# A change to a kernel

A Trainium2 kernel in Tile. Each change is traced through the code before it is run; then its result is given, and at the end why.

## The inputs

From the reference program:

~~~python
D_MODEL = 1024
BATCH = 1
SEQ = 1024
DEPTH = 2
GRID_W = 64
CTX_LEN = 256
N_MIXERS = 2
N_A = (DEPTH + N_MIXERS - 1) // N_MIXERS
N_B = DEPTH // N_MIXERS
LAST_CTX_READER = (DEPTH - 1) - ((DEPTH - 1) % N_MIXERS)
ALPHA = (2 * DEPTH) ** 0.25
BETA = (8 * DEPTH) ** -0.25
GLA_HEADS = 4
GLA_DK = D_MODEL // 2
GLA_DV = D_MODEL
GLA_DK_HEAD = GLA_DK // GLA_HEADS
GLA_DV_HEAD = GLA_DV // GLA_HEADS
GLA_RANK = 16
GLA_GATE_NORM = 16.0
GLA_CHUNK = GRID_W
GLA_Q_SCALE = GLA_DK_HEAD ** -0.5
GLA_CTX_COLS = GLA_DK + GLA_DV + 2 * GLA_RANK
GLA_IN = GLA_CTX_COLS + GLA_DK + GLA_DV
GM_WIDTH = 3 * D_MODEL
GM_GROUPS = 4
GM_CHUNK = 128
GM_ROWS_PER_CHUNK = GM_CHUNK // GRID_W
FFN_HIDDEN = -(-8 * D_MODEL // (3 * 256)) * 256
kernel_name = 'hybrid_gla_gmlp_prefix_dit'
_drawn_inputs = setup_inputs
def setup_inputs(seed: int = 0) -> dict:
    key = jax.random.key(seed)
    ks = jax.random.split(key, 24)
    D = D_MODEL
    def nrm(k, shape, s):
        return jax.random.normal(k, shape, jnp.float32) * s
    return {
        'x': nrm(ks[0], (BATCH, SEQ, D), 1.0),
        'c': nrm(ks[1], (BATCH, D), 1.0),
        'ctx': nrm(ks[2], (BATCH, CTX_LEN, D), 1.0),
        'c_ctx': nrm(ks[3], (D,), 1.0),
        'mod_w': nrm(ks[4], (DEPTH, D, 6 * D), 0.5 * D ** -0.5),
        'mod_b': nrm(ks[5], (DEPTH, 6 * D), 0.02),
        'ln_g': 1.0 + nrm(ks[6], (DEPTH, 2, D), 0.02),
        'ln_b': nrm(ks[7], (DEPTH, 2, D), 0.02),
        'gla_w_in': nrm(ks[8], (N_A, D, GLA_IN), D ** -0.5),
        'gla_w_decay': nrm(ks[9], (N_A, 2, GLA_RANK, GLA_DK), GLA_RANK ** -0.5),
        'gla_b_decay': 1.0 + nrm(ks[10], (N_A, 2, GLA_DK), 0.1),
        'gla_norm_g': 1.0 + nrm(ks[11], (N_A, GLA_DV_HEAD), 0.02),
        'gla_w_out': nrm(ks[12], (N_A, GLA_DV, D), BETA * GLA_DV ** -0.5),
        'gm_w_in': nrm(ks[13], (N_B, D, 2 * GM_WIDTH), D ** -0.5),
        'gm_ln_g': 1.0 + nrm(ks[14], (N_B, GM_WIDTH), 0.02),
        'gm_ln_b': nrm(ks[15], (N_B, GM_WIDTH), 0.02),
        'gm_w_s': nrm(ks[16], (N_B, GM_GROUPS, GM_CHUNK, GM_CHUNK), GM_CHUNK ** -0.5),
        'gm_b_s': 1.0 + nrm(ks[17], (N_B, GM_CHUNK, GM_GROUPS), 0.02),
        'gm_w_out': nrm(ks[18], (N_B, GM_WIDTH, D), BETA * GM_WIDTH ** -0.5),
        'ffn_w_gate': nrm(ks[19], (DEPTH, D, FFN_HIDDEN), D ** -0.5),
        'ffn_w_up': nrm(ks[20], (DEPTH, D, FFN_HIDDEN), D ** -0.5),
        'ffn_w_down': nrm(ks[21], (DEPTH, FFN_HIDDEN, D), BETA * FFN_HIDDEN ** -0.5),
    }
def setup_inputs(seed=0):
    import zlib
    import numpy as np
    out = dict(_drawn_inputs(seed))
    spreads = {}
    factors = {'ctx': 6.738,
     'c_ctx': 8.0,
     'mod_b': 4.215,
     'gla_w_decay': 4.64,
     'gla_b_decay': 8.0,
     'gla_norm_g': 39.487,
     'gm_ln_g': 47.88,
     'gm_ln_b': 50.073,
     'gm_b_s': 51.106}
    for name, (base, spread) in spreads.items():
        noise = np.random.default_rng([zlib.crc32(name.encode()), seed]).standard_normal(out[name].shape)
        drawn = base * np.exp(spread * noise) if base else spread * noise
        out[name] = __import__('jax').numpy.asarray(drawn.astype(out[name].dtype))
    for name, factor in factors.items():
        out[name] = (out[name] * factor).astype(out[name].dtype)
    return out
~~~

## The kernel

This version passes the check below. Parts that the changes do not touch are left out, as marked.

~~~python
import math
from contextlib import ExitStack
import concourse.bass as bass
import concourse.tile as tile
from concourse import mybir
from concourse._compat import with_exitstack
F32 = mybir.dt.float32
F32R = mybir.dt.float32r
U32 = mybir.dt.uint32
NOSYNC = mybir.DependencyInfo(mybir.DependencyClass.NoSync, mybir.DependencyReason.DATA)
AF = mybir.ActivationFunctionType
ALU = mybir.AluOpType
P = 128
D = 1024
NF = D // P
T = 1024
NT = T // P
LC = 256
NH = 4
# ... lines 20 to 24 left out
HID = 2816
NHID = HID // P
GMW = 3072
NGM = GMW // P
# ... lines 29 to 38 left out
BG = 2
EARLY = 4
BGR = 2
FBG = 2
VDEL = 2
OPEN = 1
LATE = 2
# ... lines 46 to 54 stand in the diff
def backbone(
    ctx: ExitStack,
    tc: tile.TileContext,
    x, c, ctx_in, c_ctx, mod_w, mod_b, ln_g, ln_b,
    gla_w_in, gla_w_decay, gla_b_decay, gla_norm_g, gla_w_out,
    gm_w_in, gm_ln_g, gm_ln_b, gm_w_s, gm_b_s, gm_w_out,
    ffn_w_gate, ffn_w_up, ffn_w_down,
    cst, tri, msk,
    out,
):
    nc = tc.nc
    V = nc.vector
    S = nc.scalar
    G = nc.gpsimd
# ... lines 69 to 71 left out
    rp = ctx.enter_context(tc.tile_pool(name="rp", bufs=6))
# ... lines 73 to 81 left out
    def nm(s):
        cnt[0] += 1
        return f"{s}_{cnt[0]}"
    def R(shape=(P, D), dt=F32):
        return rp.tile(list(shape), dt, tag="r", name=nm("raw"))
    def W(shape, dt=F32R):
        return wp.tile(list(shape), dt, tag="w", name=nm("w"))
    def Z(shape=(P, D), dt=F32, name="z"):
        return zp.tile(list(shape), dt, tag="z", name=nm(name))
    def SS(shape=(P, 512), dt=F32, name="s"):
        return sp.tile(list(shape), dt, tag="s", name=nm(name))
    def KK(shape=(P, P), dt=F32, name="k"):
        return kp.tile(list(shape), dt, tag="k", name=nm(name))
    def TT(n=8, name="t"):
        return tpool.tile([P, n], F32, tag="t", name=nm(name))
    def PM(shape=(P, 512)):
        return pm.tile(list(shape), F32, tag="pm", name=nm("pm"))
    def PA(shape=(P, 512)):
        return pa.tile(list(shape), F32, tag="pa", name=nm("pa"))
    def f32(ap):
        return ap.bitcast(F32)
    def sub_lo(lo, src, hi):
        V.tensor_tensor(out=lo, in0=src, in1=f32(hi), op=ALU.subtract)
    def mm3(ps, lhs, rhs, first, last):
        nc.tensor.matmul(ps, lhsT=lhs[0], rhs=rhs[0], start=first, stop=False)
        nc.tensor.matmul(ps, lhsT=lhs[0], rhs=rhs[1], start=False, stop=False)
        nc.tensor.matmul(ps, lhsT=lhs[1], rhs=rhs[0], start=False, stop=last)
    def mmf(ps, lhsT, rhs, first=True, last=True):
        nc.tensor.matmul(ps, lhsT=lhsT, rhs=rhs, start=first, stop=last)
# ... lines 111 to 120 left out
    ident = cst_t[:, 0:P]
# ... lines 122 to 125 left out
    ps = PA()
    nc.tensor.transpose(ps[:, 0:34], vec0[0:34, :], ident[0:34, 0:34])
    S.activation(cols0[:, 0:16].rearrange("p (f w) -> p f w", w=2),
                 ps[:, 0:16].rearrange("p (w f) -> p f w", w=2), AF.Silu)
# ... lines 130 to 132 left out
    def ada_acc(i, n):
        acc = Z(name="ada")
        brow = R()
        nc.sync.dma_start(brow[0:1, :], mod_b[i:i + 1, n * D:(n + 1) * D])
        for kt in range(NF):
            sc = cols0[:, 2 * kt:2 * kt + 1]
            raw = R()
            nc.sync.dma_start(raw, mod_w[i, kt * P:(kt + 1) * P, n * D:(n + 1) * D])
            if kt == 0:
                V.tensor_scalar(acc, raw, sc, None, op0=ALU.mult)
                V.tensor_tensor(out=acc[0:1, :], in0=acc[0:1, :], in1=brow[0:1, :], op=ALU.add)
            else:
                V.scalar_tensor_tensor(acc, raw, sc, acc, op0=ALU.mult, op1=ALU.add)
            if kt < NF - 1:
                yield
        return acc
    box = {}
    pending = []
    def background(steps):
        for _ in range(steps):
            if not pending:
                return
            try:
                next(pending[0])
            except StopIteration:
                pending.pop(0)
    def ada_col(acc, dst):
        ps = PA()
        for f in range(NF):
            mmf(ps[:, f:f + 1], acc[:, f * P:(f + 1) * P], ones[:, 0:1])
        V.tensor_copy(dst, ps[:, 0:NF])
    def ada_row(key, i, n):
        acc = yield from ada_acc(i, n)
        d = dr.tile([1, D], F32, name="row_" + key)
        for hh in range(2):
            sl = slice(hh * 512, (hh + 1) * 512)
            ps = PA()
            mmf(ps, ones, acc[:, sl])
            row = SS(name="grow")
            S.copy(row[0:1, :], ps[0:1, :])
            nc.sync.dma_start(d[:, sl], row[0:1, :])
        box[key] = d[0, :]
        yield
    def col_tile(name):
        return cp.tile([P, NF], F32, name=name)
    def next_cols(key, i, s, li, n_sh, n_sc):
        Sc, Bc = col_tile("S" + key), col_tile("B" + key)
        ada_col((yield from ada_acc(li, n_sh)), Bc)
        yield
        ada_col((yield from ada_acc(li, n_sc)), Sc)
        V.tensor_scalar(Sc, Sc, 1.0, None, op0=ALU.add)
        t = TT(name="lb")
        o = 48 + (i * 2 + s) * 8
        V.tensor_tensor(out=t[:, 0:NF], in0=cols1[:, o:o + 8], in1=Sc, op=ALU.mult)
        V.tensor_tensor(out=Bc, in0=Bc, in1=t[:, 0:NF], op=ALU.add)
        V.scalar_tensor_tensor(Sc, Sc, -0.5, cols1[:, 32 + o:40 + o], op0=ALU.mult, op1=ALU.mult)
        box[key] = (Sc, Bc)
# ... lines 190 to 194 left out
        for kt in range(NF):
# ... lines 196 to 207 left out
        ps = PA((P, NF, 2))
# ... lines 209 to 222 left out
    ps = PA()
# ... lines 224 to 227 left out
    def make_a(src, Sc, Bc, dst, n):
        w = n * P
        for f in range(NF):
# ... lines 231 to 235 left out
            hi, lo = dst(f)
# ... lines 237 to 246 left out
    def a_dst2(tp):
        half, o = tp // 2, (tp % 2) * 256
        return lambda f: tuple(A[half][p][f // 2][:, f % 2, o:o + 256] for p in range(2))
    def load2(src, tp):
        ts = []
# ... lines 252 to 270 left out
    def w_col(w, c0):
        raw = R((P, NF, P))
        nc.sync.dma_start(raw, w[:, c0:c0 + P].rearrange("(k p) c -> p k c", p=P))
        hi, lo = W((P, NF, P)), W((P, NF, P))
# ... lines 275 to 277 left out
    def w_blk(w, c0):
        his, los = [], []
        for g in range(2):
# ... lines 281 to 283 left out
            hi, lo = W((P, 4, 256)), W((P, 4, 256))
# ... lines 285 to 289 left out
    def w_down(w, j, grow, after=None, early=False):
        raw = Z(name="wraw") if early else R()
        load = nc.sync.dma_start(raw, w[j * P:(j + 1) * P, :])
        if early:
            queue_after(load, after)
        G.tensor_tensor(out=raw, in0=raw, in1=grow, op=ALU.mult)
        hi, lo = Z(dt=F32R, name="wd"), Z(dt=F32R, name="wd") if early else W((P, D))
# ... lines 297 to 304 left out
        for kt in range(NF):
            mm3(ps, [w[0][:, kt, :], w[1][:, kt, :]], rhs(kt), kt == 0, kt == NF - 1)
    def proj_tok(ps, wb, lhs):
        for kt in range(NF):
# ... lines 309 to 332 left out
        tc.add_manual_dep(pre.ins, after.ins.name, NOSYNC, reason="table set")
# ... lines 334 to 338 left out
    raw = R((P, NF, 32))
# ... lines 340 to 348 left out
        V.tensor_tensor(out=dst[64:96, :], in0=ps[64:96, :], in1=f32(dst[64:96, :]), op=ALU.subtract)
# ... lines 350 to 353 left out
    for half in range(2):
        ps = PM()
# ... lines 356 to 373 left out
    raw = R()
# ... lines 375 to 381 left out
    KQ = {}
    def qk_proj(c0, scale, key, half, ctile=None):
        tiles = KQ.setdefault(key, [None] * 4)
        for q in range(2):
            tiles[half * 2 + q] = Z((P, NH, 256), name=key)
        for h in range(NH):
# ... lines 388 to 390 left out
            for q in range(2):
                dst = tiles[half * 2 + q][:, h, :]
                src = ps[:, q * 256:(q + 1) * 256]
# ... lines 394 to 403 left out
        for vb in range(NH):
# ... lines 405 to 426 left out
    for _ in qk_proj(0, 1.0, "k", 1, kc):
        background(BG)
    ps = PM((P, LC))
    proj_col(ps, wa_v, ac_rhs)
    stack(ASC, ps, LC)
    for _ in v_proj(1, True):
        background(BG)
    def gates(d, stk, o):
        ps = PM()
# ... lines 436 to 438 left out
        after_set(S.activation(u, u, AF.Exp, scale=-1.0), expln)
        S.activation(u, u, AF.Ln, bias=1.0)
        V.scalar_tensor_tensor(u, ps, 0.0, u, op0=ALU.min, op1=ALU.subtract)
        g = Z((P, 2, 512), F32R, "g")
        S.copy(g[:, 0, :], u)
        G.tensor_tensor(out=g[:, 1, :], in0=u, in1=f32(g[:, 0, :]), op=ALU.subtract)
        return g
    def cums(ps, g, h, tmat):
        nc.tensor.matmul(ps, lhsT=g[:, 0, h * P:(h + 1) * P], rhs=tmat, start=True, stop=False)
        nc.tensor.matmul(ps, lhsT=g[:, 1, h * P:(h + 1) * P], rhs=tmat, start=False, stop=True)
# ... lines 449 to 459 left out
    def back_step(t):
        def put(new):
            Sb[t - 1] = new
        def load():
            vt = Z(name="vt")
            nc.sync.dma_start(vt, v_d[t * P:(t + 1) * P, :])
            return lambda h: vt[:, h * 256:(h + 1) * 256]
        return dict(d=1, stk=AS, o=t * P, old=lambda: Sb[t], put=put, v=load,
                    k=lambda h0, h1: kq("k", t, h0, h1))
    def chain(steps):
        def decay(s):
            s["g"] = gates(s["d"], s["stk"], s["o"])
        def keys(s):
            tmat, s["e0"], s["dl"] = ((TFK, 2, 1), (TBK, 0, 128))[s["d"]]
            E = s["E"] = Z((P, 4, 256), name="E")
# ... lines 475 to 490 left out
        def state(s):
            old, new, E = s["old"](), Z((P, NH, 256), name="S"), s["E"]
# ... lines 493 to 512 left out
    def rstd(ss, n, scale, eps, sqrt=False):
        v = TT(name="var")[:, 0:n]
        V.tensor_scalar(v, ss, scale, eps, op0=ALU.mult, op1=ALU.add)
# ... lines 516 to 528 left out
        V.scalar_tensor_tensor(y, w, 3.0, y, op0=ALU.subtract, op1=ALU.mult)
# ... lines 530 to 540 left out
    def stage1(n):
# ... lines 542 to 547 left out
        E = W((P, 8, P), F32)
# ... lines 549 to 554 left out
        V.tensor_tensor(out=Q[:, 1:4:2, :], in0=E[:, 1:4:2, :], in1=kh.to_broadcast([P, 2, P]), op=ALU.mult)
        V.tensor_tensor(out=Q[:, 4:6, :], in0=E[:, 4:6, :], in1=qh.to_broadcast([P, 2, P]), op=ALU.mult)
        G.tensor_tensor(out=Q[:, 6:7, :], in0=E[:, 6:7, :], in1=kh, op=ALU.mult)
        heads[n] = {"E": E, "Q": Q}
    def stage2(n):
# ... lines 560 to 564 left out
        nc.tensor.transpose(px[:, 2, :], Q[:, 3, :], ident)
        X = hd["X"] = KK(name="X")
        V.tensor_tensor(out=X, in0=px[:, 0, :], in1=diag2, op=ALU.mult)
        V.copy_predicated(X, msk_t, px[:, 1, :])
        kT = hd["kT"] = KK(name="kT")
        S.copy(kT, px[:, 2, :])
    def stage3(n):
        t, h = divmod(n, NH)
        hd, tk = heads.pop(n), tok[t]
        St.setdefault(0, S_ctx[0])
        if h == 0:
            tk["ssq"] = TT(name="ssq")
            if t < NT - 1:
                St[t + 1] = Z((P, NH, 256), name="S")
        if h % 2 == 0:
            tk["po"] = PA((P, 2, 256))
# ... lines 581 to 586 left out
        if t < NT - 1:
            pst = PA((P, 256))
            mmf(pst, hd["kT"], vh)
            V.scalar_tensor_tensor(St[t + 1][:, h, :], St[t][:, h, :], hd["E"][:, 2, P - 1:P], pst,
                                   op0=ALU.mult, op1=ALU.add)
        junk = SS((P, 256), name="junk")
        S.activation(junk, oh, AF.Square, accum_out=tk["ssq"][:, h:h + 1])
# ... lines 594 to 599 left out
    def row_tile(src, scale, after=None):
        row = Z(name="row")
        if scale == 1.0:
            queue_after(nc.sync.dma_start(row, src.partition_broadcast(P)), after)
            return row
        raw = R()
        nc.sync.dma_start(raw, src.partition_broadcast(P))
        queue_after(S.activation(row, raw, AF.Copy, scale=scale), after)
        return row
    def og_weights(fs, early=False):
        return [w_down(gla_w_out[0], f, box["g1t"], None, early) for f in fs]
    def og_lhs(fs, hl):
        for f in fs:
            hl.append([Z((P, T), F32R, "ogT") for _ in range(2)])
        for half in range(2):
            for f, h in zip(fs, hl):
                ps = PM()
                for q in range(4):
                    nc.tensor.transpose(ps[:, q * P:(q + 1) * P], OG[half * 4 + q][:, f * P:(f + 1) * P], ident)
                sl = slice(half * 512, (half + 1) * 512)
                col = norm_col[:, f % 2:f % 2 + 1]
                S.activation(h[0][:, sl], ps, AF.Copy, scale=col)
                V.scalar_tensor_tensor(h[1][:, sl], ps, col, f32(h[0][:, sl]), op0=ALU.mult, op1=ALU.subtract)
                yield
    def og_ops(fs):
        hl = []
        wds = box["wd0"] if fs[0] == 0 else og_weights(fs)
        return (lambda j, t: [hl[j][p][:, t * P:(t + 1) * P] for p in range(2)], wds, fs[0] == 0), og_lhs(fs, hl)
    og = {}
    def forward():
        stage0(0)
        for n in range(NS + 2):
            if n == NS - FR:
                box["g1t"] = row_tile(box["g1"], 1.0)
                box["wd0"] = []
            if n + FB in (NS, NS + FS):
                box["wd0"] += og_weights([len(box["wd0"])], True)
            if n == NS - 1:
                og["first"], og["steps"] = og_ops(OGB[0])
            if n >= NS + 2 - len(OGB[0]):
                next(og["steps"])
# ... lines 641 to 652 left out
            yield
    steps = ([ctx_step(1, 0), ctx_step(1, 1), ctx_step(0, 0), ctx_step(0, 1)]
             + [back_step(t) for t in range(NT - 1, 0, -1)])
    slots = chain(steps)
    fwd = forward()
    done, item = 0, 0
    for work in (qk_proj(CTX_COLS, Q_SCALE, "q", 1), qk_proj(0, 1.0, "k", 0), v_proj(0, False),
                 qk_proj(CTX_COLS, Q_SCALE, "q", 0)):
        for _ in work:
# ... lines 662 to 665 left out
            if item > 20 - LEADF:
                next(fwd)
            while done < (len(steps) + 3) * item // 20:
                next(slots, None)
# ... lines 670 to 672 left out
    for _ in fwd:
        pass
    DT0, DT1, MT = PM, PA, PA
    def down_tok(t, lhs, wds):
        res = []
        for ch in range(2):
# ... lines 679 to 682 left out
            res.append(ps)
        return res
    def add_acc(acc, pss):
        for ch in range(2):
            sl = slice(ch * 512, (ch + 1) * 512)
            V.tensor_tensor(out=acc[:, sl], in0=acc[:, sl], in1=pss[ch], op=ALU.add)
    def stats_tok(acc):
        st = kp.tile([P, 2, 6], F32, tag="st", name=nm("st"))
        for ch in range(2):
            V.bn_stats(out=st[:, ch, :], in_=acc[:, ch * 512:(ch + 1) * 512])
# ... lines 693 to 751 stand in the diff
        yield split(a22)
# ... lines 753 to 858 stand in the diff
            mean, y = stats_tok(a)
            if t in NV:
                V.tensor_scalar(a, a, mean, y, op0=ALU.subtract, op1=ALU.mult)
                return
            my = TT(name="my")[:, 0:1]
            V.scalar_tensor_tensor(my, mean, -1.0, y, op0=ALU.mult, op1=ALU.mult)
# ... lines 865 to 871 stand in the diff
    def finish_out(after):
        grow, brow = row_tile(ln_g[1, 1], -0.5, after), row_tile(ln_b[1, 1], 1.0, after)
        def norm(a, t):
            mean, y = stats_tok(a)
            cuts = 2 if t == NT - 1 else 1
            for n in range(cuts):
                w = D // cuts
                sl = slice(n * w, (n + 1) * w)
                V.scalar_tensor_tensor(a[:, sl], a[:, sl], mean, grow[:, sl], op0=ALU.subtract, op1=ALU.mult)
                V.scalar_tensor_tensor(a[:, sl], a[:, sl], y, brow[:, sl], op0=ALU.mult, op1=ALU.add)
                nc.sync.dma_start(out[0, t * P:(t + 1) * P, sl], a[:, sl])
        return norm, lambda half: iter(())
    def last_block(run, js, finish, units):
        run(js, range(4), True)
        first = finish(0)
        for n, t in enumerate(range(4, NT)):
            next(first, None)
            if n == 0:
                next(units, None)
            run(js, [t], True)
        for _ in first:
# ... lines 893 to 900 stand in the diff
        for _ in units:
            pass
    def residual(i, s, xn_d):
        def start(after):
            grow = row_tile(ln_g[i, s], -0.5 * ALPHA, after)
            for t in range(NT):
                acc[t] = Z(name="acc")
                queue_after(nc.sync.dma_start(acc[t], xn_d[t * P:(t + 1) * P, :]), after)
                V.tensor_tensor(out=acc[t], in0=acc[t], in1=grow, op=ALU.mult)
            brow = row_tile(ln_b[i, s], ALPHA, after)
            return lambda t: G.tensor_tensor(out=acc[t], in0=acc[t], in1=brow, op=ALU.add)
        return start
    def out_product(n, hidden, w_out, gate, fin, after, start, units):
        grow, wds = box.pop("opened", None) or (row_tile(box[gate], 1.0, after), {})
        hT = {}
        def prep(js):
            for j in js:
                if j not in wds:
                    wds[j] = w_down(w_out, j, grow, after=after)
                hT[j] = hidden(j, after, js is blocks[-1])
        def run(js, ts, last=False):
# ... lines 922 to 926 left out
            for t in ts:
                add_acc(acc[t], down_tok(t, lhs, [wds[j] for j in js]))
                if last:
                    norm(acc[t], t)
        sizes = SIZES[gate]
        blocks = [list(range(sum(sizes[:b]), sum(sizes[:b + 1]))) for b in range(len(sizes))]
# ... lines 933 to 941 left out
        last_block(run, blocks[-1], finish, units)
    def loaded(src):
        def hidden(j, after, apart):
            raw = R()
            nc.sync.dma_start(raw, src[j * P:(j + 1) * P, :])
            if apart:
                hs = [Z((P, 2, 512), F32R, "hT") for _ in range(2)]
                for h in range(2):
                    sl = raw[:, h * 512:(h + 1) * 512]
                    queue_after(S.copy(hs[h][:, 0], sl), after)
                    sub_lo(hs[h][:, 1], sl, hs[h][:, 0])
                return None, None, hs
            hi, lo = [Z((P, T), F32R, "hT") for _ in range(2)]
            queue_after(S.copy(hi, raw), after)
            sub_lo(lo, raw, hi)
            return hi, lo
        return hidden
    xn1 = dr.tile([T, D], F32, name="xn1")
    norm, finish = finish_next(0, 0, "SB1", xn1, box["F"])
    def og_run(ops, ts, last=False):
        lhs, wds, first = ops
        for t in ts:
            pss = down_tok(t, lhs, wds)
            if first:
                xt = R()
                nc.sync.dma_start(xt, x[0, t * P:(t + 1) * P, :])
                acc[t] = Z(name="acc")
                for ch in range(2):
                    sl = slice(ch * 512, (ch + 1) * 512)
                    V.scalar_tensor_tensor(acc[t][:, sl], xt[:, sl], ALPHA, pss[ch], op0=ALU.mult, op1=ALU.add)
            else:
                add_acc(acc[t], pss)
            if last:
# ... lines 975 to 996 stand in the diff
    h0_d = dr.tile([HID, T], F32, name="h0_d")
    h1_d = dr.tile([HID, T], F32, name="h1_d")
    xn2 = dr.tile([T, D], F32, name="xn2")
    xn3 = dr.tile([T, D], F32, name="xn3")
    for _ in og["steps"]:
        pass
    op = og["first"]
    for fs in OGB[1:]:
        nxt, steps = og_ops(fs)
        for t in range(NT):
            og_run(op, [t])
            for _ in range(2 * (t + 1) * len(fs) // NT - 2 * t * len(fs) // NT):
                next(steps)
        op = nxt
    pending += later[EARLY:]
    last_block(og_run, op, finish, ffn_units(0, h0_d, FBG))
    background(99)
    gw_in = gm_w_in[0]
    gv_d = dr.tile([T, GMW], F32, name="gv_d")
# ... lines 1016 to 1047 stand in the diff
                    if w_ == 0:
                        S.activation(vt[:, :, 0, :], q3(xs[0][n]), AF.Gelu)
                        V.tensor_tensor(out=vt[:, :, 1, :], in0=q3(r["p1"][n]), in1=q3(xs[1][n]), op=ALU.add)
                        S.activation(vt[:, :, 1, :], vt[:, :, 1, :], AF.Gelu)
                    else:
# ... lines 1053 to 1059 stand in the diff
                        gv_d[t0 * P:(t0 + 2) * P, c0 - GMW:c0 - GMW + 512].rearrange("(q p) c -> p q c", p=P),
                        vt.rearrange("p q a c -> p q (a c)"))
# ... lines 1062 to 1068 stand in the diff
    nc.sync.dma_start(bs_col, gm_b_s[0])
    per_g = NGM // GMG
    gm, vhs = {}, {}
    def v_stats():
        for t in range(NT):
            V.bn_aggr(out=mv[:, t, :], in_=gst[:, t])
        V.tensor_scalar(gr[:, 0, :], rstd(mv[:, :, 1], NT, 1.0, LN_EPS, True), -0.5, None, op0=ALU.mult)
        V.scalar_tensor_tensor(gr[:, 1, :], mv[:, :, 0], -1.0, gr[:, 0, :], op0=ALU.mult, op1=ALU.mult)
    def spatial_load(g):
        raw = gm[g] = KK(name="gw")
        nc.sync.dma_start(raw, gm_w_s[0, g])
    def spatial_turn(g):
        ps = PA((P, P))
        nc.tensor.transpose(ps, gm[g], ident)
        wT, dg = KK(name="wT"), KK(name="dg")
        V.tensor_copy(wT, ps)
        V.tensor_scalar(dg, ident, bs_col[:, g:g + 1], None, op0=ALU.mult)
        gm[g] = [wT, dg]
    def spatial_rows(g):
        wT, dg = gm[g]
        ps = PA((P, 2, P))
        mmf(ps[:, 0, :], ones, wT)
        mmf(ps[:, 1, :], ones, dg)
        rows = [KK(name="rows") for _ in range(2)]
# ... lines 1093 to 1095 left out
    def v_load(ct):
        vh = vhs[ct] = Z((P, NT, P))
        nc.sync.dma_start(vh, gv_d[:, ct * P:(ct + 1) * P].rearrange("(t p) c -> p t c", p=P))
    def v_norm(ct):
        vh = vhs[ct]
        for t in range(NT):
            S.activation(vh[:, t, :], vh[:, t, :], AF.Identity, scale=gr[:, 0, t:t + 1], bias=gr[:, 1, t:t + 1])
    def ready(u, g):
        if g is not None:
            spatial_turn(g)
        v_norm(2 * u)
        yield
        if g is not None:
            spatial_rows(g)
        v_norm(2 * u + 1)
        yield
        if u == GMW // 256 - 1:
            grow = row_tile(box["g3"], 1.0)
            box["opened"] = grow, {j: w_down(gm_w_out[0], j, grow) for j in range(OPEN)}
    def v_mix(ct, gu):
        wT, rs, rb = gm[ct // per_g]
        vh = vhs.pop(ct)
        bias = KK(name="bias")
        V.scalar_tensor_tensor(bias, rs, cols1[:, 24 + ct:25 + ct], rb,
                               op0=ALU.mult, op1=ALU.add)
        for half in range(2):
            pv = PA((P, 4, P))
            for q in range(4):
                mmf(pv[:, q, :], vh[:, half * 4 + q, :], wT)
            s = SS((P, 4, P), name="sv")
            V.scalar_tensor_tensor(s, pv, cols1[:, ct:ct + 1],
                                   bias.unsqueeze(1).to_broadcast([P, 4, P]), op0=ALU.mult, op1=ALU.add)
            sl = slice(half * 512, (half + 1) * 512)
            G.tensor_tensor(out=gu[:, sl], in0=gu[:, sl], in1=s.rearrange("p a c -> p (a c)"), op=ALU.mult)
    def v_next(u):
        if u == GMW // 256:
            return
        g = 2 * u // per_g if u == 0 else (2 * u + 2) // per_g
        g = g if g not in gm and g < GMG else None
        v_load(2 * u)
        v_load(2 * u + 1)
        if g is not None:
            spatial_load(g)
        slow.extend([VDEL, ready(u, g), 2])
# ... lines 1140 to 1160 stand in the diff
        'gm_w_out', 'ffn_w_gate', 'ffn_w_up', 'ffn_w_down']
_OUTS = [((1, T, D), 'float32')]
def _consts():
    import numpy as np
    i = np.arange(P)
    eye = np.eye(P, dtype=np.float32)
    cst = np.concatenate([eye, 1.0 + eye, np.ones((P, P), np.float32)], 1).astype(np.float32)
# ... lines 1168 to 1178 left out
def kernel(**inputs):
# ... lines 1180 to 1182 left out
    from concourse import mybir as _mybir
    from concourse.bass_utils import run_bass_kernel_spmd as _run
# ... lines 1185 to 1188 left out
    for name, a in given.items():
        a = _np.ascontiguousarray(a)
        arrays[f"in_{name}_dram"] = a
        args.append(nc.dram_tensor(f"in_{name}_dram", a.shape, _mybir.dt.from_np(a.dtype), kind="ExternalInput").ap())
    for i, (shape, dtype) in enumerate(_OUTS):
        dt = _mybir.dt.from_np(_np.dtype(dtype))
        args.append(nc.dram_tensor(f"out_{i}_dram", shape, dt, kind="ExternalOutput").ap())
# ... lines 1196 to 1199 left out
~~~

## The check

Each version is built for the chip and then run in the instruction-level simulator with its race detector on. The run must end, and the outputs must be finite and agree with the reference within bounds. A version can fail by a data race, a semaphore race, a deadlock, NaN or inf, wrong values, a read of memory that it has not written, or a refusal by the build. The simulator fills memory that was never written with NaN and refuses most reads of bytes that still belong to an earlier tile. Tile gives a tile its slot at its first write; tiles of one tag take their slots in the order in which the code first writes them, while other ready work may be reordered; a deadlock over slots is found when the kernel is built.

## Change 1, to the kernel above

~~~diff
--- before.py
+++ after.py
@@ -46,9 +46,10 @@
 LATES = (2, 0)
 LEADF = 2
 AHEAD = 17
-LEAD = 2
-GAP = 2
-DELAY = 4
+LEAD = 3
+LEADV = 2
+GAP = 1
+DELAY = 2
 OGB = [[0, 1], [2, 3], [4, 5, 6, 7]]
 SIZES = {"g2": [3] * 5 + [2, 5], "g3": [3] * 5 + [2, 2, 5], "g4": [3] * 5 + [2, 5]}
 @with_exitstack
@@ -693,59 +694,80 @@
         mv = TT(name="mv")
         V.bn_aggr(out=mv[:, 0:2], in_=st)
         return mv[:, 0:1], rstd(mv[:, 1:2], 1, 1.0, LN_EPS, True)
-    TI = {"T2": (0, 0), "T1": (0, 1), "T3": (1, 0), "T4": (1, 1)}
-    TB = [None, None]
-    def make_t(src, Sc, Bc, half):
-        b11 = [Z((P, 4, 256), F32R, "b11") for _ in range(2)]
-        b2 = [[Z((P, 2, 512), F32R, "b2") for _ in range(2)] for _ in range(2)]
-        tt = [[[Z((P, 2, 2, 256), F32R, "tt") for _ in range(2)] for _ in range(2)] for _ in range(2)]
-        TB[half] = (b11, b2, tt)
+    TB, KR = {}, {}
+    def new_op(name):
+        TB[name] = [[Z((P, 2, 512), F32R, "t" + name.lower()) for _ in range(2)] for _ in range(2)]
+    def turned(src, f):
+        ps = MT()
+        for t in range(4):
+            nc.tensor.transpose(ps[:, t * P:(t + 1) * P], src[t][:, f * P:(f + 1) * P], ident)
+        return ps
+    def make_first(src, Sc, Bc):
+        for g, name in enumerate(("B11", "B21")):
+            new_op(name)
+            KR[g] = [Z((P, 2, 512), F32, "kr") for _ in range(2)]
+            for f in range(4):
+                ff = g * 4 + f
+                S.activation(KR[g][f // 2][:, f % 2, :], turned(src, ff), AF.Identity,
+                             scale=Sc[:, ff:ff + 1], bias=Bc[:, ff:ff + 1])
+                if f % 2:
+                    hi, lo = [TB[name][p][f // 2] for p in range(2)]
+                    S.copy(hi, KR[g][f // 2])
+                    V.tensor_tensor(out=lo, in0=KR[g][f // 2], in1=f32(hi), op=ALU.subtract)
+                    yield
+    def make_second(src, Sc, Bc):
+        for name in ("T1", "T2", "T3", "B22", "T4"):
+            TB[name] = [[None] * 2 for _ in range(2)]
         for f in range(4):
             bs = []
             for g in range(2):
                 ff = g * 4 + f
-                ps = MT()
-                for t in range(4):
-                    nc.tensor.transpose(ps[:, t * P:(t + 1) * P], src[t][:, ff * P:(ff + 1) * P], ident)
                 bv = SS(name="bv")
-                S.activation(bv, ps, AF.Identity, scale=Sc[:, ff:ff + 1], bias=Bc[:, ff:ff + 1])
+                S.activation(bv, turned(src, ff), AF.Identity, scale=Sc[:, ff:ff + 1], bias=Bc[:, ff:ff + 1])
                 bs.append(bv)
             k1, k2 = bs
-            ta, tb = SS((P, 2, 256), name="ta"), SS((P, 2, 256), name="tb")
-            V.tensor_tensor(out=ta[:, 1, :], in0=k1[:, 256:512], in1=k1[:, 0:256], op=ALU.subtract)
-            V.tensor_tensor(out=tb[:, 0, :], in0=k2[:, 256:512], in1=k1[:, 256:512], op=ALU.subtract)
-            V.tensor_tensor(out=ta[:, 0, :], in0=k2[:, 256:512], in1=ta[:, 1, :], op=ALU.subtract)
-            V.tensor_tensor(out=tb[:, 1, :], in0=k2[:, 0:256], in1=ta[:, 0, :], op=ALU.subtract)
-            def split(dst, v, e):
-                S.copy(dst[0], v)
-                e.tensor_tensor(out=dst[1], in0=v, in1=f32(dst[0]), op=ALU.subtract)
-            fo = f % 2
-            split([b[:, f, :] for b in b11], k1[:, 0:256], G)
-            split([b2[p][f // 2][:, fo, :] for p in range(2)], k2, G)
-            split([tt[p][0][f // 2][:, :, fo, :] for p in range(2)], ta, V)
-            split([tt[p][1][f // 2][:, :, fo, :] for p in range(2)], tb, V)
+            o1, o2 = [KR[g][f // 2][:, f % 2, :] for g in range(2)]
+            t1, t2, t3 = [SS(name=n) for n in ("ta", "tb", "tc")]
+            sub = ALU.subtract
+            def split(name, v, e):
+                for p in range(2):
+                    if f % 2 == 0:
+                        TB[name][p][f // 2] = Z((P, 2, 512), F32R, "t" + name.lower())
+                hi, lo = [TB[name][p][f // 2][:, f % 2, :] for p in range(2)]
+                S.copy(hi, v)
+                e.tensor_tensor(out=lo, in0=v, in1=f32(hi), op=sub)
+            V.tensor_tensor(out=t1, in0=k1, in1=o1, op=sub)
+            V.tensor_tensor(out=t2, in0=k2, in1=t1, op=sub)
+            split("T2", t2, V)
+            split("T1", t1, V)
+            V.tensor_tensor(out=t3, in0=k2, in1=k1, op=sub)
+            V.tensor_tensor(out=t2, in0=o2, in1=t2, op=sub)
+            split("T3", t3, G)
+            split("B22", k2, G)
+            split("T4", t2, V)
             yield
-    def t_op(i, kt, half, p):
-        b11, b2, tt = TB[half]
-        if i == "B11":
-            return b11[p][:, kt, :]
-        if i in ("B21", "B22"):
-            o = 0 if i == "B21" else 256
-            return b2[p][kt // 2][:, kt % 2, o:o + 256]
-        m, w = TI[i]
-        return tt[p][m][kt // 2][:, w, kt % 2, :]
-    PROD = [("A11", "B11", 0), ("S2", "T2", 1), ("S1", "T1", 2), ("A12", "B21", 0),
-            ("S3", "T3", 1), ("S4", "B22", 2), ("A22", "T4", 1)]
-    def w_ops(blk, split):
-        a11, a12, a21, a22, s3 = blk
+    def t_op(i, kt, p):
+        return TB[i][p][kt // 2][:, kt % 2, :]
+    P1, P2 = ("A11", "B11", 0), ("A12", "B21", 0)
+    P3, P4 = ("S4", "B22", 2), ("A22", "T4", 1)
+    P5, P6, P7 = ("S1", "T1", 2), ("S2", "T2", 1), ("S3", "T3", 1)
+    PROD = [P1, P6, P5, P2, P7, P3, P4]
+    REST = [P6, P5, P7, P3, P4]
+    def w_ops(first, second, s3, split, lead):
+        a11, a12 = first()
         sub, add = ALU.subtract, ALU.add
         yield split(a11)
+        if lead:
+            yield split(a12)
+        a21, a22 = second()
+        s3 = s3()
         G.tensor_tensor(out=s3, in0=a11, in1=a21, op=sub)
         V.tensor_tensor(out=a21, in0=a21, in1=a22, op=add)
         V.tensor_tensor(out=a11, in0=a21, in1=a11, op=sub)
         yield split(a11)
         yield split(a21)
-        yield split(a12)
+        if not lead:
+            yield split(a12)
         G.tensor_tensor(out=a12, in0=a12, in1=a11, op=sub)
         yield split(s3)
         yield split(a12)
@@ -753,106 +775,111 @@
     slow = []
     def hp():
         return tc.high_priority(30)
-    def run_units(units):
-        ops = list(units[0][0]())
+    def step():
+        if slow:
+            slow[0] -= 1
+            if slow[0] < 0:
+                slow[0] = slow[2] - 1
+                if next(slow[1], 1) == 1:
+                    slow.clear()
+    def run_units(units, lead):
+        gens = [u[0](True) for u in units[:lead]] or [units[0][0](False)]
+        rs, xss = [{} for _ in units], [{} for _ in units]
+        def prod(n, p, op):
+            _, product, acc_of, _ = units[n]
+            xs, r = xss[n], rs[n]
+            new = p[2] not in xs
+            if new:
+                xs[p[2]] = acc_of(p[2])
+            product(xs[p[2]], op, p[1], new)
+            step()
+            def piece(k):
+                r[k] = [SS(name=k) for _ in xs[p[2]]]
+                return zip(r[k], xs[p[2]])
+            with hp():
+                if p is P1:
+                    for d, q in piece("p1"):
+                        box["p1"] = S.copy(d, q)
+                elif p is P6 or p is P7:
+                    for (d, q), b in zip(piece("u2" if p is P6 else "u3"), r["p1"]):
+                        V.tensor_tensor(out=d, in0=b, in1=q, op=ALU.add)
+                elif p is P5:
+                    for d, q in piece("e"):
+                        S.copy(d, q)
+        ops = [next(g) for g in gens]
         yield
-        for n, (_, product, accs, hs, use) in enumerate(units):
-            nxt = units[n + 1][0]() if n + 1 < len(units) else None
-            xs = accs()
-            x1, x2, x3 = xs
-            r, new, spare = {}, [], []
-            def piece(k, like):
-                if hs is None or len(hs) == 2:
-                    r[k] = [SS(name=k) for _ in like]
-                else:
-                    if not spare:
-                        t = SS(name=k)
-                        spare.extend([t[:, 256:512], t[:, 0:256]])
-                    r[k] = [spare.pop()]
-                return zip(r[k], like)
-            for m, (_, i, x) in enumerate(PROD):
-                product(xs[x], ops[m], i, m < 3)
-                if slow:
-                    slow[0] -= 1
-                    if slow[0] < 0:
-                        slow[0] = slow[2] - 1
-                        if next(slow[1], 1) == 1:
-                            slow.clear()
-                with hp():
-                    if m == 0:
-                        for d, q in piece("p1", x1):
-                            box["p0"], box["p1"] = box.get("p1"), S.copy(d, cut(q, hs))
-                    elif m == 1 or m == 4:
-                        for (d, q), p in zip(piece("u2" if m == 1 else "u3", x2), r["p1"]):
-                            V.tensor_tensor(out=d, in0=p, in1=cut(q, hs), op=ALU.add)
-                    elif m == 2:
-                        for d, q in piece("e", x3):
-                            S.copy(d, cut(q, hs))
-                if nxt is not None:
-                    new.append(next(nxt))
-            ops = new
-            use(xs, r)
+        if lead:
+            nxt = []
+            for n in range(lead):
+                prod(n, P1, ops[n])
+                nxt.append(next(gens[n]))
+            for n in range(lead):
+                prod(n, P2, nxt[n])
+            ops = []
             yield
-    def cut(t, hs):
-        if hs is None or len(hs) == 2:
-            return t
-        return t[:, hs[0] * 256:hs[0] * 256 + 256]
-    def unit_col(w, c0, hs, use):
-        def operands():
+        gen = gens[0]
+        for n, (_, _, _, use) in enumerate(units):
+            follow = None
+            if n + 1 < len(units):
+                follow = gens[n + 1] if n + 1 < lead else units[n + 1][0](False)
+            new = []
+            for m, p in enumerate(REST if n < lead else PROD):
+                while len(ops) <= m:
+                    ops.append(next(gen))
+                prod(n, p, ops[m])
+                if follow is not None and (n + 1 >= lead or m < 5):
+                    new.append(next(follow))
+            ops, gen = new, follow
+            use(xss[n], rs[n])
+            yield
+    def unit_col(w, c0, use):
+        def operands(lead):
             raws = []
-            for g in range(2):
-                raw = R((P, 4, 256))
-                nc.sync.dma_start(
-                    raw, w[g * 512:(g + 1) * 512, c0:c0 + 256].rearrange("(k p) c -> p k c", p=P))
-                raws.append(raw)
-            s3 = SS((P, 4, P), name="s3")
-            return w_ops((raws[0][:, :, 0:P], raws[1][:, :, 0:P], raws[0][:, :, P:256], raws[1][:, :, P:256], s3),
-                         split)
+            def load():
+                for g in range(2):
+                    raw = R((P, 4, 256))
+                    nc.sync.dma_start(
+                        raw, w[g * 512:(g + 1) * 512, c0:c0 + 256].rearrange("(k p) c -> p k c", p=P))
+                    raws.append(raw)
+                return [raw[:, :, 0:P] for raw in raws]
+            return w_ops(load, lambda: [raw[:, :, P:256] for raw in raws], lambda: SS((P, 4, P), name="s3"),
+                         split, lead)
         def split(src):
             op = W((P, 2, 4, P))
             S.copy(op[:, 0], src)
             sub_lo(op[:, 1], src, op[:, 0])
             return op
         def product(ps, op, i, first):
-            for h in hs:
-                o = ps[0][:, h * 256:(h + 1) * 256]
-                for kt in range(4):
-                    for n, (a, b) in enumerate(((0, 0), (0, 1), (1, 0))):
-                        nc.tensor.matmul(o, lhsT=op[:, a, kt, :], rhs=t_op(i, kt, h, b),
-                                         start=first and h == hs[0] and kt == 0 and n == 0, stop=kt == 3 and n == 2,
-                                         skip_group_check=True)
-        return operands, product, lambda: ([PM()], [PM()], [PA()]), hs, use
-    def halves(t, hs, w):
-        return t.rearrange("p (h w t) -> p h w t", h=len(hs), w=2)[:, :, w, :]
-    def h3(t, hs):
-        return cut(t, hs).rearrange("p (h t) -> p h t", t=256)
-    def r3(t):
-        return t.rearrange("p (h t) -> p h t", t=256)
-    def act_blocks(func, ga, gb, xs, r, hs):
-        S.activation(halves(ga, hs, 0), h3(xs[0][0], hs), func)
-        V.tensor_tensor(out=halves(gb, hs, 0), in0=r3(r["p1"][0]), in1=h3(xs[1][0], hs), op=ALU.add)
-        last = G.tensor_tensor(out=halves(gb, hs, 1), in0=r3(r["u3"][0]), in1=r3(r["e"][0]), op=ALU.add)
-        V.tensor_tensor(out=halves(ga, hs, 1), in0=r3(r["u2"][0]), in1=h3(xs[2][0], hs), op=ALU.add)
-        S.activation(halves(ga, hs, 1), halves(ga, hs, 1), func)
+            for kt in range(4):
+                for n, (a, b) in enumerate(((0, 0), (0, 1), (1, 0))):
+                    nc.tensor.matmul(ps[0], lhsT=op[:, a, kt, :], rhs=t_op(i, kt, b),
+                                     start=first and kt == 0 and n == 0, stop=kt == 3 and n == 2,
+                                     skip_group_check=True)
+        return operands, product, lambda x: [(PM, PM, PA)[x]()], use
+    def half(t, w):
+        return t[:, w * 512:(w + 1) * 512]
+    def act_blocks(func, ga, gb, xs, r):
+        S.activation(half(ga, 0), xs[0][0], func)
+        V.tensor_tensor(out=half(gb, 0), in0=r["p1"][0], in1=xs[1][0], op=ALU.add)
+        last = G.tensor_tensor(out=half(gb, 1), in0=r["u3"][0], in1=r["e"][0], op=ALU.add)
+        V.tensor_tensor(out=half(ga, 1), in0=r["u2"][0], in1=xs[2][0], op=ALU.add)
+        S.activation(half(ga, 1), half(ga, 1), func)
         S.activation(gb, gb, func)
         return last
-    def mul_blocks(ga, gb, xs, r, hs):
+    def mul_blocks(ga, gb, xs, r):
         def mul(e, dst, in1):
             e.tensor_tensor(out=dst, in0=dst, in1=in1, op=ALU.mult)
-        mul(V, halves(ga, hs, 0), h3(xs[0][0], hs))
+        mul(V, half(ga, 0), xs[0][0])
         for k, x, g, w in (("p1", 1, gb, 0), ("u2", 2, ga, 1)):
             t = r[k][0]
-            V.tensor_tensor(out=t, in0=t, in1=cut(xs[x][0], hs), op=ALU.add)
-            mul(V, halves(g, hs, w), r3(t))
+            V.tensor_tensor(out=t, in0=t, in1=xs[x][0], op=ALU.add)
+            mul(V, half(g, w), t)
         t = r["u3"][0]
         G.tensor_tensor(out=t, in0=t, in1=r["e"][0], op=ALU.add)
-        mul(G, halves(gb, hs, 1), r3(t))
-    def store_rows(dst, c0, ga, gb, hs):
-        sl = slice(hs[0] * 512, (hs[-1] + 1) * 512)
-        nc.sync.dma_start(dst[c0:c0 + P, sl], ga)
-        nc.sync.dma_start(dst[c0 + P:c0 + 2 * P, sl], gb)
-    def unit_order(n):
-        return [(0, [0]), (0, [1])] + [(u, [0, 1]) for u in range(1, n)]
+        mul(G, half(gb, 1), t)
+    def store_rows(dst, c0, ga, gb):
+        nc.sync.dma_start(dst[c0:c0 + P, :], ga)
+        nc.sync.dma_start(dst[c0 + P:c0 + 2 * P, :], gb)
     acc = [None] * NT
     def finish_next(i, s, key, xn_d, after):
         def norm(a, t):
@@ -865,7 +892,7 @@
             S.activation(a, a, AF.Identity, scale=y, bias=my)
         def finish(half):
             ts = range(half * 4, half * 4 + 4)
-            yield from make_t([acc[t] for t in ts], *box[key], half)
+            yield from (make_first, make_second)[half]([acc[t] for t in ts], *box[key])
             for t in ts:
                 nc.sync.dma_start(xn_d[t * P:(t + 1) * P, :], acc[t])
         return norm, finish
@@ -893,8 +920,7 @@
             pass
         second = finish(1)
         slow.extend([DELAY, second, GAP])
-        for _ in range(box["lead"]):
-            next(units, None)
+        next(units, None)
         slow.clear()
         for _ in second:
             pass
@@ -975,22 +1001,18 @@
                 norm(acc[t], t)
     def ffn_units(i, h_d, steps):
         tiles = {}
-        def gate(u, hs):
+        def gate(u):
             def use(xs, r):
-                if len(hs) == 1:
-                    tiles[u] = [SS(name="gate"), SS(name="gate")]
-                else:
-                    tiles[u] = [Z(name="gate"), Z(name="gate")]
-                box["last"] = act_blocks(AF.Silu, *tiles[u], xs, r, hs)
-            return unit_col(ffn_w_gate[i], u * 256, hs, use)
-        def up(u, hs):
+                tiles[u] = [Z(name="gate"), Z(name="gate")]
+                box["last"] = act_blocks(AF.Silu, *tiles[u], xs, r)
+            return unit_col(ffn_w_gate[i], u * 256, use)
+        def up(u):
             def use(xs, r):
-                mul_blocks(*tiles[u], xs, r, hs)
-                store_rows(h_d, u * 256, *tiles[u], hs)
+                mul_blocks(*tiles[u], xs, r)
+                store_rows(h_d, u * 256, *tiles[u])
                 background(steps)
-            return unit_col(ffn_w_up[i], u * 256, hs, use)
-        box["lead"] = LEAD
-        return run_units([k(u, hs) for u, hs in unit_order(HID // 256) for k in (gate, up)])
+            return unit_col(ffn_w_up[i], u * 256, use)
+        return run_units([k(u) for u in range(HID // 256) for k in (gate, up)], LEAD)
     def ffn_down(i, h_d, key, ln, xn_d, fin, units):
         out_product(NHID, loaded(h_d), ffn_w_down[i], key, fin, box["last"],
                     residual(*ln, xn_d), units)
@@ -1016,32 +1038,30 @@
     gu_d = dr.tile([GMW, T], F32, name="gu_d")
     NVB = GMW // 512
     gst = cp.tile([P, NT, NVB, 6], F32, name="gst")
-    def unit_tok(w, c0, vb, hs):
+    def unit_tok(w, c0, vb):
         def load(g, o):
             raw = R((P, 4, 256))
             nc.sync.dma_start(raw, w[g * 512:(g + 1) * 512, c0 + o:c0 + o + 256].rearrange("(k p) c -> p k c", p=P))
             return raw
-        def operands():
-            return w_ops((load(0, 0), load(1, 0), load(0, 256), load(1, 256), Z((P, 4, 256), name="s3")), split)
+        def operands(lead):
+            return w_ops(lambda: [load(0, 0), load(1, 0)], lambda: [load(0, 256), load(1, 256)],
+                         lambda: Z((P, 4, 256), name="s3"), split, lead)
         def split(src):
             hi, lo = W((P, 4, 256)), W((P, 4, 256))
             S.copy(hi, src)
             sub_lo(lo, src, hi)
             return hi, lo
         def product(ps, op, i, first):
-            for hi_, h in enumerate(hs):
+            for h in range(2):
                 for q in range(2):
-                    o = ps[hi_][:, q * 256:(q + 1) * 256]
+                    o, t = ps[h][:, q * 256:(q + 1) * 256], h * 2 + q
                     for kt in range(4):
                         for n, (a, b) in enumerate(((0, 0), (0, 1), (1, 0))):
-                            nc.tensor.matmul(o, lhsT=t_op(i, kt, h, b)[:, q * P:(q + 1) * P], rhs=op[a][:, kt, :],
+                            nc.tensor.matmul(o, lhsT=t_op(i, kt, b)[:, t * P:(t + 1) * P], rhs=op[a][:, kt, :],
                                              start=first and q == 0 and kt == 0 and n == 0, stop=kt == 3 and n == 2,
                                              skip_group_check=True)
-        nh = len(hs)
-        def accs():
-            return [PM() for _ in range(nh)], [PM() for _ in range(nh)], [PA() for _ in range(nh)]
         def use(xs, r):
-            for n, h in enumerate(hs):
+            for n in range(2):
                 for w_ in range(2):
                     vt = Z((P, 2, 2, 256), name="gv")
                     q3 = lambda t: t.rearrange("p (s c) -> p s c", s=2)
@@ -1053,7 +1073,7 @@
                         V.tensor_tensor(out=vt[:, :, 0, :], in0=q3(r["u2"][n]), in1=q3(xs[2][n]), op=ALU.add)
                         G.tensor_tensor(out=vt[:, :, 1, :], in0=q3(r["u3"][n]), in1=q3(r["e"][n]), op=ALU.add)
                         S.activation(vt, vt, AF.Gelu)
-                    t0 = h * 4 + w_ * 2
+                    t0 = w_ * 4 + n * 2
                     for q in range(2):
                         V.bn_stats(out=gst[:, t0 + q, vb, :], in_=vt[:, q].rearrange("p a c -> p (a c)"))
                     nc.sync.dma_start(
@@ -1062,7 +1082,8 @@
             if vb == NVB - 1:
                 v_stats()
                 v_next(0)
-        return operands, product, accs, None, use
+        x1 = PA if vb == 0 else PM
+        return operands, product, lambda x: [(PM, x1, PA)[x]() for _ in range(2)], use
     mv = cp.tile([P, NT, 2], F32, name="gmv")
     gr = cp.tile([P, 2, NT], F32, name="grs")
     bs_col = cp.tile([P, GMG], F32, name="bs_col")
@@ -1140,21 +1161,18 @@
     def unit_u(u):
         def use(xs, r):
             ga, gb = Z(name="gu"), Z(name="gu")
-            box["last"] = act_blocks(AF.Gelu, ga, gb, xs, r, [0, 1])
+            box["last"] = act_blocks(AF.Gelu, ga, gb, xs, r)
             v_mix(2 * u, ga)
             v_mix(2 * u + 1, gb)
-            store_rows(gu_d, u * 256, ga, gb, [0, 1])
+            store_rows(gu_d, u * 256, ga, gb)
             v_next(u + 1)
-        return unit_col(gw_in, u * 256, [0, 1], use)
+        return unit_col(gw_in, u * 256, use)
     def gm_units():
-        box["lead"] = 1
-        return run_units([unit_tok(gw_in, GMW + vb * 512, vb, hs)
-                          for vb, hs in [(0, [0]), (0, [1])] + [(b, [0, 1]) for b in range(1, NVB)]]
-                         + [unit_u(u) for u in range(GMW // 256)])
+        return run_units([unit_tok(gw_in, GMW + vb * 512, vb) for vb in range(NVB)]
+                         + [unit_u(u) for u in range(GMW // 256)], LEADV)
     ffn_down(0, h0_d, "g2", (0, 0), xn1, lambda after: finish_next(0, 1, "SB2", xn2, after), gm_units())
     out_product(NGM, loaded(gu_d), gm_w_out[0], "g3", lambda after: finish_next(1, 0, "SB3", xn3, after),
                 box["p1"], residual(0, 1, xn2), ffn_units(1, h1_d, 0))
-    box["lead"] = 0
     ffn_down(1, h1_d, "g4", (1, 0), xn3, finish_out, iter(()))
 _INS = ['x', 'c', 'ctx', 'c_ctx', 'mod_w', 'mod_b', 'ln_g', 'ln_b', 'gla_w_in', 'gla_w_decay',
         'gla_b_decay', 'gla_norm_g', 'gla_w_out', 'gm_w_in', 'gm_ln_g', 'gm_ln_b', 'gm_w_s', 'gm_b_s',
~~~

### Trace

1. Hunks in order.
 - Constants: LEAD 2→3, new LEADV 2, GAP 1, DELAY 2.
 - `make_t` becomes `make_first`/`make_second`. `TB` and `KR` hold tag "z" tiles, scratch is tag "s", and `turned` uses `MT`=PA banks.
 - `w_ops` takes `first`, `second`, `s3` as callables plus `lead`. It touches tags "r" and "w", with `s3` in "s" or "z".
 - `run_units` is rewritten: a `lead` group does P1 then P2 first, and the rest follows `REST` or `PROD`.
 - `unit_col` computes all 512 columns in one matmul. `half`, `act_blocks`, `mul_blocks` and `store_rows` lose `hs`.
 - `finish` selects `make_first`/`make_second`. `last_block` advances `units` once.
 - `ffn_units`, `unit_tok`, `unit_u` and `gm_units` follow; `x1` is PA when `vb == 0`.

2. Algebra of the right operands. `make_first` keeps o1=B11 and o2=B21 (tokens 0..511), and k1=B12, k2=B22 come from tokens 512..1023. Then t1=B12−B11, t2=B22−t1, t3=B22−B12, and the last `t2 = o2 - t2` gives T4=B21−T2. The old code had the same four: `ta[:, 1]`, `ta[:, 0]`, `tb[:, 0]`, `tb[:, 1]`. T2 is split before `t2` is overwritten, a dependency Tile tracks on the tile. Closed.

3. Algebra of the left operands. Non-lead yields are A11, S2, S1, A12, S3, S4, A22, matching `PROD` = P1, P6, P5, P2, P7, P3, P4. Lead yields are A11, A12, then S2, S1, S3, S4, A22, matching `REST`. The accumulators give C11=P1+P2, C21=p1+(P6+P7+P4), C12=u2+(P5+P3), C22=u3+e. The copy `p1` is coded before P2 adds to the bank. Values agree.

4. Does a start flag clear a live partial sum? In `unit_col`, `start=first and kt == 0 and n == 0` fires once per accumulator, and `new` is false for P2. In `unit_tok`, two 256-column pieces share a bank, with start only at q=0. The Trainium skill's PSUM page says a start clears the bits of the whole 2 KiB bank and a later matmul overwrites where the bit is clear, so q=1 begins properly on its disjoint columns. Closed.

5. Token indices. `t_op(i, kt, b)[:, t * P:(t + 1) * P]` with t=h*2+q runs 0..3 inside 512 columns. The output tiles go to `t0 = w_ * 4 + n * 2`: w_=1, n=1, q=1 gives 7. All eight are covered once. The operands for row block 4..7 are B11, B22 and T operands, consistent with step 2.

6. The `slow` counter. With [2, second, 1], the third call to `step` advances it, then every call does. LEAD=3 has six calls: the four last advance `make_second` through f=0..3. LEADV=2 has four calls, two of which advance, and `for _ in second` drains the rest before REST is coded. T2 is therefore written before P6 reads it.

7. Accumulator banks. FFN lead holds three PM tiles, then one more PM and one PA. The token lead holds four PM tiles, and unit 0 then takes two PA for x1 and two PA for x2. The buffer counts of `pm` and `pa` are on left-out lines, so no total is formed here.

8. Tag "r": `rp` has `bufs=6`. FFN lead: `ops = [next(g) for g in gens]` loads two raws per unit, 3×2=6. In the visible code of `last_block`, the following `make_second` draws only "s" and "z", plus PA. At n=0 unit 0's five remaining operands and unit 1's five need no more R, because `second` there is only a slice. Unit 3 begins at n=2, after units 0 to 2 have coded all their operands. Six fits.

9. Tag "r" for the token lead: is the count also at most six? `first` loads two raws, `second` loads two more. After `ops`: units 0 and 1 hold a11 and a12 each, four slots. P1 and P2 advance each generator to `yield split(a12)`, with no load. Then n=0, m=0:
 - `while len(ops) <= m: ops.append(next(gen))` resumes unit 0 into `second()`, loading a21 and a22: six live. It yields S2.
 - `prod` runs P6.
 - `new.append(next(follow))`, with follow=`gens[1]` and m<5, resumes unit 1 into `second()`: R tiles seven and eight.
 Unit 0 still has uncoded reads of all four raws: S1 from a21, `a12 - a11`, S4 from a12, A22 from a22. Eight are live against six.

10. Can reordering free two slots? Unit 0's a11 is last read by `G.tensor_tensor(out=s3, ...)`, the S2 split, and the G subtraction into a12. That subtraction writes no new tile of a tag, so it may run early; one slot comes free and tile seven (unit 1's a21) can load. Tile eight (unit 1's a22) needs another.
 - Unit 0's a21 waits for its S1 split, a12 for the S4 split, a22 for the A22 split. Each writes new "w" tiles.
 - Those "w" tiles are coded after unit 1's S2 pair, which is coded at the end of m=0. Tiles of one tag are first written in code order, so the S1 pair cannot precede unit 1's S2 pair.
 - Unit 1's S2 is `a21 + a22 - a11`, which needs tile eight.
 - Unit 1's own a11 is read by that same S2 line, its a12 by S4, and its a21 by S1. None is released earlier.
 The cycle is: tile eight waits for a release from unit 0 or 1; every such release waits for a "w" tile behind unit 1's S2; that S2 waits for tile eight.

11. Does any other size of "w" alter this? More "w" slots would not, since the order of first writes, not the count, holds S1 back. For comparison: unit 3's loads begin when unit 2 has only S4 and A22 uncoded, so two plus four is six. Only the lead pair exceeds the pool.

12. Remaining hunks. `mul_blocks` and `act_blocks` read `r["p1"]`, `u2`, `u3`, `e`, all written in `prod`. G operands there are SBUF tiles, never PSUM. `iter(())` for the last call gives `next(units, None)` without error.

13. Forecast: the arithmetic, token indices and start flags hold. The token lead of `gm_units` codes eight live "r" tiles on a pool of six, with one slot recoverable by reordering and two needed. This is independent of schedule, so the build is expected to find a slot deadlock before any data is computed.

Verdict before the run: it deadlocks (chance of passing: 7 in 100).

### Result

The version deadlocked.

~~~text
DeadlockException: Deadlock detected!
Tile raw_2091_11856 (needed by I-11857, InstDMACopy from kernel.py::1044) is waiting for a slot of tag 'r' of pool 'rp' (bufs=6); all of that tag's slots are held by raw_1971_11164, raw_1974_11170, raw_1975_11172, raw_2081_11788, raw_2082_11790, raw_2090_11854.
If the tiles on a line above must be live at the same time, raise bufs= for their tag or give some of them another tag.
  line 1214, in kernel: with _tile.TileContext(nc) as tc:
~~~

## Trying a fix

Steps 9 and 10 found it: raw_2091 is unit 1's a22; raw_1971, raw_2081, raw_2082 are unit 0's a12, a21, a22; raw_1974, raw_1975, raw_2090 are unit 1's. The `m < 5` prefetch must wait until unit 0 needs only two raws.

~~~diff
--- before.py
+++ after.py
@@ -828,5 +828,5 @@
                     ops.append(next(gen))
                 prod(n, p, ops[m])
-                if follow is not None and (n + 1 >= lead or m < 5):
+                if follow is not None and (n + 1 >= lead or m > 1):
                     new.append(next(follow))
             ops, gen = new, follow
~~~

At m=2 unit 0 has coded S2, S1 and S3, so only a12 and a22 remain; with unit 1's four raws that makes six. The `while` line fetches the two operands not prefetched. Unit 1's S4 and A22 then follow some of unit 2's "w" tiles, five operands or ten tiles at most. Unit 2 already asks for fourteen. The "w" and "s" counts are unprinted, and a shortage there is the main risk. Chance of passing: 66 in 100.

The patched version deadlocked.

~~~text
DeadlockException: Deadlock detected!
Tile pm_2192_12883 (needed by I-12908, InstMatmult from kernel.py::1060) is waiting for a slot of tag 'pm' of pool 'pm' (bufs=4); all of that tag's slots are held by pm_2151_12448, pm_2158_12509, pm_2159_12510, pm_2191_12882.
Tile w_2177_12738 (needed by I-12740, InstTensorCopy from kernel.py::1051) is waiting for a slot of tag 'w' of pool 'wp' (bufs=6); all of that tag's slots are held by w_2156_12505, w_2157_12506, w_2165_12571, w_2166_12572, w_2173_12681, w_2174_12682.
Tile raw_2203_12998 (needed by I-12999, InstDMACopy from kernel.py::1044) is waiting for a slot of tag 'r' of pool 'rp' (bufs=6); all of that tag's slots are held by raw_2122_12178, raw_2130_12240, raw_2155_12503, raw_2163_12565, raw_2195_12936, raw_2196_12938.
If the tiles on a line above must be live at the same time, raise bufs= for their tag or give some of them another tag.
[cut]
~~~

### A second try, on top of the first

The first fault is gone: the build passes units 0 and 1 of `gm_units`, but the patch fell short over operand order. By a count of names, w_2177 is unit 3's S3. The six "w" slots hold its A11 (w_2156, w_2157), S2 (w_2165, w_2166) and A12 (w_2173, w_2174). Unit 2 received five operands, so the `while` codes its S4 behind five of unit 3's and its A22 behind six. Unit 3's P1 needs pm_2192, but unit 2 keeps pm_2151, pm_2158 and pm_2159 until P3 and P4. Those need S4 and A22, which also keep raw_2122 and raw_2130. The message is cut there. A repair must code each unit's remaining operands before its follower resumes; the top of the unit loop does that for every unit.

~~~diff
--- before.py
+++ after.py
@@ -824,9 +824,8 @@
                 follow = gens[n + 1] if n + 1 < lead else units[n + 1][0](False)
             new = []
+            ops.extend(gen)
             for m, p in enumerate(REST if n < lead else PROD):
-                while len(ops) <= m:
-                    ops.append(next(gen))
                 prod(n, p, ops[m])
-                if follow is not None and (n + 1 >= lead or m > 1):
+                if follow is not None:
                     new.append(next(follow))
             ops, gen = new, follow
~~~

`ops.extend(gen)` codes what a unit lacks before its follower resumes, so operands and products share one order and a "w" slot waits only for an earlier product. Unit 1's second loads now follow all of unit 0's splits, so the "r" cycle stays broken without the delay. Five operands of unit 0 are coded ahead, fewer than the usual seven. Pools with unprinted counts, "z", "s" and "pa", might still hide a fault past unit 3. Chance of passing: 77 in 100.

The patched version passed the check.

The pass bears out the second cause and clears the doubt about "z", "s" and "pa" for the check, though the patched version was not run on a chip. The patch cures both cycles and keeps the lead group. It gives up interleaving the first lead unit's remaining operands with its own products, and moves the last two operands of the first unit after the lead group (unit 2 of `gm_units`, unit 3 of `ffn_units`) ahead of that unit's loop. The first try's "must wait" holds only for the order of coding: `ops.extend(gen)` puts unit 0's splits before the prefetch, so no delay by `m` is needed. The second try's "must code" is too strict, since the message also offers a higher `bufs=`, which was not tried.

## Why change 1 failed

The order of first writes decides the case. The check's description says that tiles of one tag are first written in code order; with all six "r" slots held, and no other of those raws free to be released first, a raw is therefore stuck if its last split writes a "w" tile coded behind one that needs the next raw.

The second fault follows from the same rule. A unit that receives five operands but runs the seven products of `PROD` has two left to code, and these fall behind its follower's "w" tiles. The follower's tiles fill the slots, while the products that would free them wait for accumulator banks that the earlier unit still holds. The slot counts of "w" and "pm" come from the second message.

Before the change, `ops = list(units[0][0]())` coded all of the first unit's operands. After that, `new.append(next(nxt))` gave each unit seven operands during the seven products of the unit in front, so none was left over.

On a chip. The build stops while the instructions are being ordered, so no program exists and nothing reaches a chip.

The trace in hindsight. The forecast was right, by the right cause. Steps 9 and 10 decided it, and the first message agrees.

Step 11's count of "r" tiles holds: two plus four is six, and only the lead pair exceeds that pool. The step stopped there, however. It noted that unit 2 has S4 and A22 uncoded when unit 3 loads, but did not ask where their "w" tiles then stand in the order of first writes. That was a second fault, hidden behind the first and shown by the first try's run.

Step 7 left the bank totals open because the `pm` and `pa` counts are left out. The patched version has the same accumulators and passes, so that doubt closes.

To carry over. When a generator's tile loads are made lazy and two generators are interleaved, count the live tiles of the tag at each resume, and check whether the releases wait on tiles of another tag coded after the next load's reader. Make the same check wherever a unit starts with fewer operands than it has products: if those left over are fetched inside the product loop after its follower has been resumed, they are coded behind its follower's.
